# A change to a kernel

A Trainium2 kernel in raw Bass. Each change is traced through the code before it is run; then its result is given, and at the end why.

## The inputs

From the reference program:

~~~python
D_MODEL = 1024
BATCH = 1
SEQ = 256
DEPTH = 2
CHUNK = 64
D_HEAD = 64
QBLOCK = 128
ROPE_THETA = 10000.0
EPS = 1e-6
A_HEADS = 4
A_DV = 2 * D_HEAD
B_HEADS = 8
B_LOOKBACK = 8
B_BAND = (B_LOOKBACK + 1) * CHUNK
B_MAX_REL = 256
B_REL_SIZE = CHUNK + B_MAX_REL
C_HEADS = 4
C_DV = 2 * D_HEAD
N_BRANCH = 3
D_FF = 2816
A_QK = A_HEADS * 2 * D_HEAD
A_V = A_HEADS * A_DV
B_QKV = B_HEADS * D_HEAD
C_QK = C_HEADS * D_HEAD
C_V = C_HEADS * C_DV
SPLITS = (A_QK, A_QK, A_V, B_QKV, B_QKV, B_QKV, C_QK, C_QK, C_V, C_V, N_BRANCH * D_MODEL)
IN_COLS = sum(SPLITS)
DEPTH_2 = 1
GRID_W = 64
CTX_LEN = 256
D_MIX = D_MODEL
F_WIDTH = D_MIX // 4
N_FGROUPS = 4
FGROUP_DIM = F_WIDTH // N_FGROUPS
SSD_WIDTH = D_MIX - F_WIDTH
SSD_HEAD_DIM = 64
SSD_HEADS = SSD_WIDTH // SSD_HEAD_DIM
SSD_GROUPS = 4
HEADS_PER_GROUP = SSD_HEADS // SSD_GROUPS
D_STATE = 128
BC_WIDTH = SSD_GROUPS * D_STATE
CONV_DIM = SSD_WIDTH + 2 * BC_WIDTH
D_CONV = 7
CHUNK_2 = 128
XBC_OFF = F_WIDTH + SSD_WIDTH
def setup_inputs(seed=0):
    out = dict(first_inputs(seed))
    for name, value in second_inputs(seed + 1).items():
        if name != "x":
            out[name + "_2"] = value
    return out
def setup_inputs(seed=0):
    import zlib
    import numpy as np
    out = dict(_drawn_inputs(seed))
    spreads = {}
    factors = {'ffn1_norm': 3.332,
     'a_q_norm': 4.504,
     'a_k_norm': 4.52,
     'a_lambda_q1': 4.159,
     'a_subln': 4.328,
     'b_q_norm': 8.0,
     'b_k_norm': 8.0,
     'c_out_norm': 16.975,
     'ffn2_norm': 4.953,
     'b_ada_2': 13.679,
     'g_post_mix_2': 23.712,
     'g_post_ffn_2': 23.832,
     'conv_b_2': 46.529,
     'd_skip_2': 46.222,
     'g_ssd_2': 23.336,
     'a_lambda_q2': 3.685,
     'b_rel_bias': 3.731,
     'ctx_2': 8.0,
     'c_ctx_2': 7.156,
     'g_pre_mix_2': 7.481,
     'g_pre_ffn_2': 6.224,
     'a_log_2': 3.793}
    for name, (base, spread) in spreads.items():
        noise = np.random.default_rng([zlib.crc32(name.encode()), seed]).standard_normal(out[name].shape)
        drawn = base * np.exp(spread * noise) if base else spread * noise
        out[name] = __import__('jax').numpy.asarray(drawn.astype(out[name].dtype))
    for name, factor in factors.items():
        out[name] = (out[name] * factor).astype(out[name].dtype)
    return out
~~~

## The kernel

This version passes the check below. Parts that the changes do not touch are left out, as marked.

~~~python
import math
from contextlib import ExitStack
import numpy as np
import concourse.bass as bass
from concourse import mybir
F32 = mybir.dt.float32
F32R = mybir.dt.float32r
ALU = mybir.AluOpType
ACT = mybir.ActivationFunctionType
AX = mybir.AxisListType
P = 128
D = 1024
KT = D // P
S = 256
# ... lines 15 to 17 left out
FC = DFF // P
FI = FC // 2
# ... lines 20 to 27 left out
NGATE = 12
# ... lines 29 to 31 left out
LAYER_SLABS = FFN20 + FFN_SLABS
# ... lines 33 to 44 left out
def ada_of(f, i):
    return ADA_FFN * f + i - 2 if f < N_ADA // ADA_FFN and 2 <= i < 2 + ADA_FFN else None
ORDER = (("dt", 0), ("conv", 0), ("uz", 0), ("uz", 1), ("conv", 1), ("conv", 2), ("conv", 3), ("conv", 4), ("conv", 5),
# ... lines 48 to 50 left out
N_CTX = 6
# ... lines 52 to 55 left out
    after = {}
# ... lines 57 to 80 left out
    def done(self, ins):
        self.n += 1
        ins.then_inc(self.sem, 1)
        self.eng.wait_ge(self.sem, self.n)
# ... lines 85 to 100 left out
ROW = 64
NH = 12
NG = 4
XC = 6
# ... lines 105 to 109 left out
RB = 258
def build_program(nc, t):
# ... lines 112 to 132 left out
    ident = sb("ident", [P, P])
    ones = sb("ones", [P, P])
# ... lines 135 to 137 left out
    sel = sb("sel", [P, 32])
# ... lines 139 to 153 left out
    g0 = operand_base()
# ... lines 155 to 169 left out
    score0 = at("score0", [P, 8, P], F32, t0 + 4096)
    sq = at("sq", [P, KT, S], F32, t0)
    for first in (hhi0, g0, a0, c0, t0, base[0]):
# ... lines 173 to 177 left out
    pT = sb("pT", [P, 16, P])
# ... lines 179 to 186 left out
    m_hi = at("m_hi", [P, KT, S], F32R, hhi0)
# ... lines 188 to 268 left out
    ps = ctx.enter_context(nc.psum_tensor("ps", [P, 8, 512], F32))
    ps_flat = ps[:, :, :].rearrange("p b n -> p (b n)")
# ... lines 271 to 281 left out
    x_ready = sem("x_ready")
# ... lines 283 to 288 left out
    gate_scaled, gate_evac, sig_ready, hid_ready, hid_hi_ready, hid_lo_ready = (
        sem(n) for n in ("gate_scaled", "gate_evac", "sig_ready", "hid_ready", "hid_hi_ready", "hid_lo_ready"))
# ... lines 291 to 294 left out
    att_free = sem("att_free")
    gsig_scaled, gsig_done = sem("gsig_scaled"), sem("gsig_done")
# ... lines 297 to 303 left out
    br_evac = sem("br_evac")
# ... lines 305 to 309 left out
    mods_evac, mods_summed, rows_evac = sem("mods_evac"), sem("mods_summed"), sem("rows_evac")
# ... lines 311 to 315 left out
    cdt_done, csums_done, h0_ready = (
        sem(n) for n in ("cdt_done", "csums_done", "h0_ready"))
# ... lines 318 to 336 left out
    NATT = 17
    TA, SA1, SA0, TB, WA, PVA, SB1, SB0, TC, WB1, PVB1, WB0, PVB0, SC, PVC, TYAB, TYC = range(NATT)
# ... lines 339 to 351 left out
    def _(sp):
# ... lines 353 to 364 left out
        for l in range(DEPTH):
            first = l * LAYER_SLABS
            for pos in range(LAYER_SLABS):
# ... lines 368 to 373 left out
                if l == 0 and pos == FFN20 + 8:
                    for dst, src in ((ctxT, "ctx"), (pc, "pc")):
                        sp.dma_start(dst.ap(), t[src]).then_inc(ctx_landed, 16)
                if l == DEPTH - 1 and pos == FFN20 + 8:
                    sp.wait_ge(m_ready, 2 * DEPTH)
                    for dst, src in ((dft_tok, "dft_tok"), (dft_chan, "dft_chan"), (tri, "tri")):
                        sp.dma_start(dst.ap(), t[src]).then_inc(tables_landed, 16)
# ... lines 381 to 388 left out
    def _(pool):
        step = Steps(pool, pool_step)
        def cut_lo(g):
            slot = PLACE[g] % NS
            pool.wait_ge(hi_done[slot], SPLITS[g])
            for c in (slice(0, SLAB // 2), slice(SLAB // 2, SLAB)):
                ins = pool.tensor_tensor(wlo[:, slot, c], raw[:, slot, c], whi[:, slot, c].bitcast(F32), ALU.subtract)
            ins.then_inc(lo_done[slot], 1)
# ... lines 397 to 429 left out
        for j in range(N_CTX):
# ... lines 431 to 433 left out
            for h in range(2):
                c = 2 * j + h
                if 1 <= c <= 10:
                    cols = slice(h * S, (h + 1) * S)
                    dst = cxs_t[:, c - 1, :] if c <= XC else cb_t[:, c - 1 - XC, :]
# ... lines 439 to 451 left out
        for p in range(5, WOUT20):
            for j in (2 * (p - 5), 2 * (p - 5) + 1):
                pool.wait_ge(conv_sig, j + 1)
                dst = xs_t[:, j, :] if j < XC else b_t[:, j - XC, :] if j < 10 else c_t[:, j - 10, :]
                pool.tensor_tensor(dst, pre[:, j % 3, :], cex[:, j % 3, :], ALU.mult).then_inc(conv_silu, 1)
# ... lines 457 to 485 left out
    def _(act):
        step = Steps(act, act_step)
        def cut_hi(g):
            if N_SLABS <= g < CTX0:
                return
            slot = PLACE[g] % NS
            act.wait_ge(landed[slot], 16 * (PLACE[g] // NS + 1))
            act.activation(whi[:, slot, :], raw[:, slot, :], ACT.Copy).then_inc(hi_done[slot], 1)
        def split_piece(n, j):
            if n == 0:
                act.wait_ge(x_landed[j], 16)
            else:
                act.wait_ge(x_ready, 4 * (n - 1) + j + 1)
# ... lines 499 to 507 left out
        def ada_evacuate(a, bank):
            ada_used(act, a)
            at_least(act, mods_summed, a)
            act.activation(ada_rows[:, :], ps[:, bank, 0:256], ACT.Copy).then_inc(rows_evac, 1)
# ... lines 512 to 521 left out
        def ffn(g0, f):
            def gate_sigmoid(i):
                act.wait_ge(gate_scaled, f * FI + i + 1)
                sigmoid(t_exp[:, :]).then_inc(sig_ready, 1)
            def hidden_hi(i):
                act.wait_ge(hid_ready, f * FI + i + 1)
                if i >= 2:
                    slab_used(act, g0 + down_at(i - 2))
                act.activation(hid_hi[i % 2][:, :, :], t_hid[:, :], ACT.Copy).then_inc(hid_hi_ready, 1)
            def ctx_half(j):
                return slice(S if j == 0 else 0, S if j == N_CTX - 1 else 2 * S)
            def ctx_conv(i):
                bank = 6 - 2 * (i % 2)
# ... lines 535 to 537 left out
                if j is not None:
                    cols = slice(0, S if j == N_CTX - 1 else 2 * S)
                    slab_used(act, CTX0 + j)
                    at_least(act, cconv_low, j - 1)
                    if j == 2:
                        act.wait_ge(cdt_done, 1)
                    act.activation(cpre[:, j % 2, cols], ps[:, bank, cols], ACT.Copy).then_inc(cpre_evac, 1)
# ... lines 545 to 554 left out
                if i == 8:
                    act.wait_ge(csums_done, 1)
                    act.activation(tail_c, ps[:, bank, 0:48], ACT.Exp).then_inc(tail_ready, 1)
            def ctx_tokens(i):
                bank = 6 - 2 * (i % 2)
# ... lines 560 to 563 left out
                for h in range(2):
                    c = 2 * j + h
                    if 1 <= c <= 10:
                        q = c - 1 if c <= XC else c - 1 - XC
# ... lines 568 to 573 stand in the diff
                act.wait_ge(cmod_ready, 1)
                slab_used(act, g0 - 1)
# ... lines 576 to 582 stand in the diff
                    ada_evacuate(ada_of(f, i), 6 - 2 * (i % 2))
                gate_sigmoid(i)
                if f == 2 and i == 1:
# ... lines 586 to 590 left out
                cut_hi(g0 + 3 * i + 3)
# ... lines 592 to 594 left out
                cut_hi(g0 + 3 * i + 4)
                if i < FI - 1:
                    cut_hi(g0 + 3 * i + 5)
        act.wait_ge(gains_landed, 16)
        act.dma_start(cvec[:, :], t["cvec"]).then_inc(cvec_landed, 16)
        act.dma_start(ones[:, :], t["ones"]).then_inc(ones_landed, 16)
        for dst, src in ((ident, "ident"), (rope_cos, "rope_cos"),
                         (rope_sin, "rope_sin"), (decay, "decay")):
            act.dma_start(dst.ap(), t[src]).then_inc(const_landed, 16)
# ... lines 604 to 608 left out
        for l in range(DEPTH):
# ... lines 610 to 639 left out
            def head_squares(qk, dst, g):
                act.wait_ge(proj_evac, NGRP * l + g)
                act.activation(dst, qk[:, :, :, :].rearrange("p t c n -> p (t c n)"), ACT.Square).then_inc(head_sq, 1)
            def small_rsqrt(k, width):
                act.wait_ge(stats_ready, 4 * l + k + 1)
# ... lines 645 to 653 stand in the diff
                    ins = act.activation(score[:, h, :], score[:, h, :], ACT.Exp,
                                         bias=small[:, 128 + 8 * k + h:129 + 8 * k + h],
                                         accum_out=small[:, 160 + 8 * k + h:161 + 8 * k + h])
                ins.then_inc(exps_ready, 1)
            def gate_exp(k):
                act.wait_ge(gsig_scaled, NGATE * l + k + 1)
# ... lines 660 to 668 left out
            small_rsqrt(0, 32)
            group(2)
            cut_hi(m + 8)
            cut_hi(m + 9)
            group(3)
# ... lines 674 to 683 stand in the diff
            cut_hi(m + 15)
            exps(0, score1)
            group(6)
            cut_hi(m + 16)
            cut_hi(m + 17)
            exps(1, score0)
            group(7)
            evacuate(TB, qkT[:, :, :], 2048)
# ... lines 692 to 694 left out
            evacuate(WA, pT[:, 0:12, :], 1536)
            cut_hi(m + 20)
            cut_hi(m + 21)
            evacuate(PVA, y_a[:, :, :], 1024)
# ... lines 699 to 703 left out
            evacuate(TC, qkT[:, 0:4, :], 1024)
            cut_hi(m + 24)
            exps(3, score0)
            small_rsqrt(2, 8)
# ... lines 708 to 710 left out
            evacuate(WB1, pT[:, :, :], 2048)
            cut_hi(m + 26)
            gate_exp(4)
# ... lines 714 to 720 stand in the diff
            cut_hi(m + 29)
            gate_exp(7)
            cut_hi(m + 30)
            evacuate(PVC, y_c[:, :, :], 1024)
            gate_exp(8)
            small_rsqrt(3, 8)
            cut_hi(m + 31)
            act.wait_ge(att_full, l * NATT + TYAB + 1)
            act.activation(yT_hi[:, 0:8, :], ps_flat[:, 2048:4096], ACT.Copy).then_inc(yT_hi_ready, 1)
# ... lines 730 to 737 left out
            act.activation(yT_hi[:, 8:12, :], ps_flat[:, 2048:3072], ACT.Copy).then_inc(yT_hi_ready, 1)
            cut_hi(m + 36)
            cut_hi(m + 37)
            for half in range(2):
                act.wait_ge(m_ready, 2 * l + half + 1)
                act.activation(m_hi[:, 4 * half:4 * half + 4, :], merged[:, 4 * half:4 * half + 4, :],
                               ACT.Copy).then_inc(m_hi_ready, 1)
                cut_hi(m + 38 + half)
# ... lines 746 to 762 left out
        for j in range(4):
            act.wait_ge(x_ready, 4 * NF3 - 3 + j)
# ... lines 765 to 793 left out
        def tokens(q):
            act.wait_ge(tok_done, q + 1)
            dst = xs_tok[:, :, 2 * q * P:(2 * q + 2) * P] if q < 3 else b_tok[:, :, 2 * (q - 3) * P:(2 * q - 4) * P]
            act.activation(dst.rearrange("p t (c n) -> p c t n", n=P), ps[:, 6, :].rearrange("p (c t n) -> p c t n", t=ST, n=P),
                           ACT.Copy).then_inc(tok_ready, 1)
# ... lines 799 to 805 left out
        for c, (kind, j) in enumerate(ORDER):
            if c == 6:
                act.wait_ge(dft1_done, 1)
                act.activation(w1[:, :, :], ps_flat[:, 2048:3072], ACT.Copy).then_inc(w1_ready, 1)
# ... lines 810 to 816 left out
            if kind == "dt":
                wait_chunk(act, c)
                act.activation(dtT[0:24, :], ps[0:24, c % 4, 0:S], ACT.Copy).then_inc(dtT_ready, 1)
# ... lines 820 to 827 left out
            else:
                wait_chunk(act, c)
                dst = u_t[:, j, :] if j < 2 else z_t[:, j - 2, :]
                act.activation(dst, ps[:, c % 4, 0:S], ACT.Copy).then_inc(uz_evac, 1)
            if c == 7:
                act.wait_ge(dft2_done, 1)
                act.activation(u_t[:, :, :], ps[:, 6, :], ACT.Copy).then_inc(dft_ready, 1)
# ... lines 835 to 843 left out
        act.activation(hhi[:, 0:2, :], u_t[:, :, :], ACT.Copy).then_inc(ycat_hi_ready, 1)
# ... lines 845 to 848 left out
        for j in range(1, 4):
            act.wait_ge(y_normed, j)
            act.activation(hhi[:, 2 * j:2 * j + 2, :], z_t[:, 2 * j - 2:2 * j, :], ACT.Copy).then_inc(ycat_hi_ready, 1)
# ... lines 852 to 876 left out
    def _(pe):
# ... lines 878 to 881 left out
        def ada(a, bank):
# ... lines 883 to 886 left out
            for j in range(2):
                for kk in range(4):
                    k = 4 * j + kk
                    ins = pe.matmul(ps[32 * kk:32 * kk + 32, bank, 0:256], c_pad[:, k, :], raw[:, slot, k * 256:(k + 1) * 256],
                                    start=(j == 0), stop=(j == 1), tile_position=(0, 32 * kk))
            ins.then_inc(used[slot], 1)
        def ada_sum(a, bank):
            pe.wait_ge(rows_evac, a + 1)
            cols = ada_rows[:, :].rearrange("p (m s n) -> p m s n", m=2, s=4)
            for q in range(4):
# ... lines 897 to 902 stand in the diff
            w_hi, w_lo = (w[:, slot, b * P:(b + 1) * P] for w in (whi, wlo))
            pe.matmul(out, w_hi, hi, start=start, stop=False, skip_group_check=skip)
            pe.matmul(out, w_lo, hi, start=False, stop=False, skip_group_check=skip)
            return pe.matmul(out, w_hi, lo, start=False, stop=stop, skip_group_check=skip)
        def token_sums(n, token_major):
            bank = 6 if token_major else 7
# ... lines 909 to 911 left out
            for k in range(2):
                ins = pe.matmul(ps[:, bank, 0:S], ones[:, :], sq[:, k, :], start=(k == 0), stop=(k == 1))
            if token_major:
                for tt in range(ST):
                    for k in range(2):
                        ins = pe.matmul(ps[:, bank, S + tt:S + tt + 1], sq[:, k, tt * P:(tt + 1) * P],
                                        ones[:, 0:1], start=(k == 0), stop=(k == 1))
            ins.then_inc(ssum_done, 1)
        def ffn(g0, f, n, h_hi, h_lo):
            def chunk(g, bank):
                slot = weights(g)
                for c in range(2):
                    for k in range(KT):
                        ins = block3(ps[:, bank, c * S:(c + 1) * S], slot, c * KT + k, h_hi[:, k, :],
                                     h_lo[:, k, :], start=(k == 0), stop=(k == KT - 1))
                ins.then_inc(used[slot], 1)
            def down(i):
                slot = weights(g0 + down_at(i))
                pe.wait_ge(hid_lo_ready, f * FI + i + 1)
# ... lines 931 to 937 left out
            def ctx_first(i):
                bank = 6 - 2 * (i % 2)
                j = ctx_of(f, i)
                if j is not None:
# ... lines 942 to 944 left out
                    for c in range(1 if j == N_CTX - 1 else 2):
                        for k in range(KT):
                            ins = block3(ps[:, bank, c * S:(c + 1) * S], slot, c * KT + k, hhi[:, k, :], hlo[:, k, :],
                                         start=(k == 0), stop=(k == KT - 1))
                    ins.then_inc(used[slot], 1)
                if i == 8:
# ... lines 951 to 953 left out
                    sums = (((GT, dAc[0][:, f_]), (ones[:, :], dAc[1][:, f_])), ((LT, dAc[0][:, b_]),),
                            ((GT, dAc[1][:, f_]),), ((LT, dAc[1][:, b_]), (ones[:, :], dAc[0][:, b_])))
                    for q, terms in enumerate(sums):
                        for t_, (lhs, rhs) in enumerate(terms):
                            ins = pe.matmul(ps[:, bank, 12 * q:12 * q + 12], lhs, rhs, start=(t_ == 0), stop=(t_ == len(terms) - 1))
                    ins.then_inc(csums_done, 1)
            def ctx_second(i):
                bank = 6 - 2 * (i % 2)
                if i == 3:
                    pe.wait_ge(cpre_evac, 2)
# ... lines 964 to 970 stand in the diff
                    if i == 8:
                        pe.wait_ge(tail_ready, 1)
                    pe.wait_ge(cconv_silu, j + 1)
                    for h in range(2):
                        c = 2 * j + h
                        if 1 <= c <= 10:
                            src = cxs_t[:, c - 1, :] if c <= XC else cb_t[:, c - 1 - XC, :]
                            for tt in range(ST):
                                ins = pe.transpose(ps[:, bank, h * S + tt * P:h * S + (tt + 1) * P],
                                                   src[:, tt * P:(tt + 1) * P], ident[:, :])
                    ins.then_inc(ctok_done, 1)
            def ctx_evacuated(i):
                if ctx_of(f, i) is not None:
# ... lines 984 to 988 left out
            at_least(pe, gate_evac, f * FI)
            at_least(pe, hid_ready, f * FI)
            for j in range(4):
                pe.wait_ge(h_lo_ready, 4 * n + j + 1)
                for half in range(2):
                    slot = weights(g0 + half) if j == 0 else PLACE[g0 + half] % NS
                    for c in range(2):
                        for k in (2 * j, 2 * j + 1):
                            ins = block3(ps[:, 4 + half, c * S:(c + 1) * S], slot, c * KT + k, h_hi[:, k, :], h_lo[:, k, :],
# ... lines 998 to 1000 left out
            if f == 2:
                pe.wait_ge(csq_ready, 1)
                for k in range(2):
                    ins = pe.matmul(ps[:, 7, S:2 * S], ones[:, :], csq[:, k, :], start=(k == 0), stop=(k == 1))
# ... lines 1005 to 1022 stand in the diff
                if i >= 2:
                    pe.wait_ge(hid_ready, f * FI + i - 1)
                elif n < NF3:
                    pe.wait_ge(var_ready, n + 1)
# ... lines 1027 to 1034 stand in the diff
            slot = weights(g0 + down_at(FI - 1))
            pe.wait_ge(hid_lo_ready, f * FI + FI)
            hi, lo = hid_hi[(FI - 1) % 2], hid_lo[(FI - 1) % 2]
            for m in range(KT):
                for k in range(2):
                    ins = block3(ps[:, m // 2, (m % 2) * S:(m % 2 + 1) * S], slot, k * KT + m,
# ... lines 1041 to 1044 left out
        for l in range(DEPTH):
# ... lines 1046 to 1048 left out
            def group(g):
                if g >= 2:
                    pe.wait_ge(proj_evac, NGRP * l + g - 1)
                for half in range(2):
                    slot = weights(m + PROJ0 + 2 * g + half)
                    for kk in range(4):
                        k = 4 * half + kk
# ... lines 1056 to 1063 left out
                            ins = pe.matmul(out, h_lo, w_hi, start=False, stop=(k == KT - 1))
                    ins.then_inc(used[slot], 1)
                if g == 0:
# ... lines 1067 to 1075 stand in the diff
                for j in range(4):
                    for par in range(2):
                        rows = slice(64 * par, 64 * par + 64)
                        c = 2048 + (4 * par + j) * width
# ... lines 1080 to 1092 stand in the diff
                                     h1lo[:, kk, :], start=(kk == 0), stop=(kk == KT - 1))
                ins.then_inc(used[slot], 1)
            def q_and_k(qk, heads_per_tile_cols):
                return [qk[:, tt, part, c * P:(c + 1) * P] for part in range(2)
                        for c in range(heads_per_tile_cols) for tt in range(ST)]
            def values(h):
                cols = slice(h * P, (h + 1) * P)
                pe.matmul(ps[:, 5, cols], pT[:, 3 * h, :], vA[:, 0, cols], start=True, stop=False)
                pe.matmul(ps[:, 5, cols], pT[:, 3 * h + 1, :], vA[:, 1, cols], start=False, stop=True)
                return pe.matmul(ps[:, 4, cols], pT[:, 3 * h + 2, :], vA[:, 0, cols], start=True, stop=True)
# ... lines 1103 to 1109 left out
            stage(TA)
# ... lines 1111 to 1113 left out
            stage(SA1)
            scores(SA1, S)
            group(6)
            stage(SA0)
            scores(SA0, P)
            group(7)
            stage(TB)
# ... lines 1121 to 1123 left out
            stage(WA)
            pe.wait_ge(w_ready, l + 1)
            transposes(WA, [src for h in range(AH)
                            for src in (score1[:, h, 0:P], score1[:, h, P:S], score0[:, h, :])])
            gate_slab(0)
            stage(PVA)
# ... lines 1130 to 1132 left out
            stage(SB1)
            scores(SB1, S)
            gate_slab(1)
            stage(SB0)
            scores(SB0, P)
            gate_slab(2)
# ... lines 1139 to 1145 stand in the diff
            transposes(WB1, [score1[:, p, kt * P:(kt + 1) * P] for p in range(8) for kt in range(2)])
            gate_slab(5)
            stage(PVB1)
            for p in range(8):
                for kt in range(2):
# ... lines 1151 to 1159 stand in the diff
                ins = pe.matmul(ps[:, 4, b_head(p)], pT[:, p, :], vB[:, 0, b_head(p)], start=True, stop=True)
            ins.then_inc(att_full, 1)
            gate_slab(7)
            stage(SC)
# ... lines 1164 to 1172 left out
            gate_slab(8)
            stage(PVC)
            for h in range(CH):
                cols = slice(h * P, (h + 1) * P)
                pe.matmul(ps[:, 4, cols], pTC[:, h, 0, 0:P], vC[:, 0, cols], start=True, stop=True)
                for kt in range(2):
                    ins = pe.matmul(ps[:, 5, cols], pTC[:, h, kt, P:S], vC[:, kt, cols],
                                    start=(kt == 0), stop=(kt == 1))
            ins.then_inc(att_full, 1)
            gate_slab(9)
# ... lines 1183 to 1193 stand in the diff
                if q == 4:
                    stage(NATT)
# ... lines 1196 to 1203 stand in the diff
                                     start=(k == 0), stop=(k == 3))
                ins.then_inc(used[slot], 1)
            def wout(q, half):
                slot = weights(m + WOUT0 + q) if half == 0 else PLACE[m + WOUT0 + q] % NS
# ... lines 1208 to 1214 stand in the diff
            wout(0, 0)
            wout(1, 0)
            wout(0, 1)
# ... lines 1218 to 1223 left out
        def sums2(k, count, bank, src, waits):
            for j in range(count):
                if j % 2 == 0:
                    pe.wait_ge(sq2_ready, waits[j // 2])
                ins = pe.matmul(ps[:, bank, 0:S], ones[:, :], src[:, j, :], start=(j == 0), stop=(j == count - 1))
            ins.then_inc(sum2_done, 1)
        b2 = BLOCK2_0
        pe.wait_ge(x_ready, 4 * NF3 - 3)
        sums2(0, KT, 0, sq[:, :, :], [1, 2, 3, 4])
        def state(d, g, bank, pairs):
            for j, (lhs, rhs) in enumerate(pairs):
                ins = pe.matmul(ps[:, bank + 2 * d + g // 2, (g % 2) * S:(g % 2) * S + 192], lhs[:, g * P:(g + 1) * P],
                                rhs[:, g * 192:(g + 1) * 192], start=(j == 0), stop=(j == len(pairs) - 1))
            return ins
        pe.wait_ge(hid_ready, 2 * DEPTH * FI)
# ... lines 1239 to 1249 left out
        for j in range(4):
            pe.wait_ge(hx_lo_ready, j + 1)
            if j == 0:
                pe.wait_ge(var2_ready, 1)
                pe.wait_ge(x_ready, 4 * NF3)
# ... lines 1255 to 1261 left out
        def projection(c):
            slot = weights(b2 + c // 2)
            before, j = ORDER[c - 4]
            pe.wait_ge({"dt": dtT_ready, "conv": conv_ready, "uz": uz_evac}[before], j + 1)
# ... lines 1266 to 1380 left out
        def wout(q, first, last):
            slot = weights(b2 + WOUT20 + q) if first == 0 else PLACE[b2 + WOUT20 + q] % NS
            for c in range(2):
                for k in range(first, last):
                    if q == 0 and c == 0 and k % 2 == 0:
                        pe.wait_ge(ycat_lo_ready, k // 2 + 1)
                    ins = block3(ps[:, 4 + q, c * S:(c + 1) * S], slot, c * KT + k, hhi[:, k, :], hlo[:, k, :],
# ... lines 1388 to 1403 left out
    def _(dve):
        step = Steps(dve, dve_step)
        done = step.done
# ... lines 1407 to 1416 stand in the diff
            slot = PLACE[g] % NS
            dve.wait_ge(hi_done[slot], SPLITS[g])
            tt_(wlo[:, slot, :], raw[:, slot, :], whi[:, slot, :].bitcast(F32), ALU.subtract).then_inc(lo_done[slot], 1)
        def token_scale(n, width):
            bank = 6 if width == RB else 7
            dve.wait_ge(ssum_done, n + 1)
            dve.tensor_scalar(var[:, 0:width], ps[:, bank, 0:width], 1.0 / D, EPS, ALU.mult, ALU.add)\
# ... lines 1424 to 1427 left out
        def mods_out(a, bank):
            dve.wait_ge(mods_summed, a + 1)
            done(dve.transpose(ada_turned[:, :], ps[:, bank, 256:320]))
            dve.tensor_copy(mods_raw[:, 2 * a:2 * a + 2, :],
                            ada_turned[:, :].rearrange("p (m n) -> p m n", m=2)[:, :, 0:2]).then_inc(mods_evac, 1)
# ... lines 1433 to 1447 left out
        def add_ffn(g0, f):
            def update(j):
# ... lines 1450 to 1453 left out
                x2 = xT[:, 2 * j:2 * j + 2, :].rearrange("p a b -> p (a b)")
                dve.scalar_tensor_tensor(x2, ps[:, j, :], 0.5, x2, ALU.mult, ALU.add).then_inc(x_ready, 1)
# ... lines 1456 to 1460 left out
        def modulation(first, last):
            m = slice(first, last)
            dve.wait_ge(ctx_landed, 32)
            dve.wait_ge(mods_evac, last // 2)
# ... lines 1465 to 1470 left out
        def dt_plus(v):
            dve.wait_ge(dt_exp, v + 1)
            dve.tensor_scalar(dabs[v], du[v], 1.0, None, ALU.add).then_inc(dt_u, 1)
# ... lines 1474 to 1487 left out
        def ctx_conv(j, h):
            c = 2 * j + h
            if 1 <= c <= 10:
                q = c - 1
                cols = slice(h * S, (h + 1) * S)
                dve.wait_ge(cpre_evac, j + 1)
                at_least(dve, cconv_silu, j - 1)
                src, dst = cpre[:, j % 2, cols], cpost[:, j % 2, cols]
                done(dve.tensor_scalar(dst, src, conv_w[:, q, mid:mid + 1], conv_b[:, q:q + 1], ALU.mult, ALU.add))
                for d in (-3, -2, -1, 1, 2, 3):
                    lo, hi = max(0, -d), S - max(0, d)
                    done(dve.scalar_tensor_tensor(dst[:, lo:hi], src[:, lo + d:hi + d], conv_w[:, q, mid + d:mid + d + 1],
                                                  dst[:, lo:hi], ALU.mult, ALU.add))
                ins = dve.tensor_scalar(ccex[:, j % 2, cols], dst, LOWEST, None, ALU.max)
                if h == 1 or c == 10:
                    ins.then_inc(cconv_low, 1)
        def ffn(g0, f):
            r2b = rscale[:, 0:S].unsqueeze(1).to_broadcast([P, 2, S])
            pair = "p (a b) -> p a b"
            def gate(i):
                bank = 4 + 2 * (i % 2)
                slab_used(dve, g0 + 3 * i - 1 if i else g0)
                tt_(t_gate[:, :].rearrange(pair, a=2), ps[:, bank, :].rearrange(pair, a=2), r2b, ALU.mult)\
                    .then_inc(gate_evac, 1)
                dve.wait_ge(gate_evac, f * FI + i + 1)
                dve.tensor_scalar(t_exp[:, :], t_gate[:, :], LOWEST, None, ALU.max).then_inc(gate_scaled, 1)
                done(tt_(t_up[:, :].rearrange(pair, a=2), t_gate[:, :].rearrange(pair, a=2), r2b, ALU.mult))
            def up(i):
                bank = 5 + 2 * (i % 2)
                dve.wait_ge(sig_ready, f * FI + i + 1)
                done(tt_(t_up[:, :], t_up[:, :], t_exp[:, :], ALU.mult))
                slab_used(dve, g0 + 3 * i if i else g0 + 1)
                tt_(t_hid[:, :], ps[:, bank, :], t_up[:, :], ALU.mult).then_inc(hid_ready, 1)
            def hidden_lo(i):
                dve.wait_ge(hid_hi_ready, f * FI + i + 1)
                tt_(hid_lo[i % 2][:, :, :].rearrange("p a b -> p (a b)"), t_hid[:, :],
# ... lines 1524 to 1531 stand in the diff
                cut_lo(g0 + 3 * i + 2)
                if f == 3 and 0 <= i - 3 < N_CTX:
                    ctx_conv(i - 3, 0)
                up(i)
# ... lines 1536 to 1543 stand in the diff
                else:
                    hidden_lo(i)
                    cut_lo(g0 + 3 * i + 3)
                if f == 3 and 0 <= i - 3 < N_CTX:
                    ctx_conv(i - 3, 1)
                cut_lo(g0 + 3 * i + 4)
                if f == 2 and i == 2:
                    modulation(0, 2 * KT)
                    done(dve.tensor_scalar(amix[:, :, :], mods[:, KT:2 * KT, :], 1.0, None, ALU.add))
# ... lines 1553 to 1555 left out
                if f == 2 and i == 4:
                    dve.wait_ge(cnorm_ready, 1)
                    for k in range(KT):
                        ins = dve.tensor_scalar(ctxT[:, k, :], ctxT[:, k, :], amix[:, k, 1:2], mods[:, k, 1:2], ALU.mult, ALU.add)
# ... lines 1560 to 1582 left out
        for l in range(DEPTH):
# ... lines 1584 to 1590 left out
            if l == 1:
                dve.wait_ge(csum_done, 1)
                dve.tensor_scalar(cvar[:, :], ps[:, 7, S:2 * S], 1.0 / D, EPS, ALU.mult, ALU.add).then_inc(cvar_ready, 1)
            if l == 0:
# ... lines 1595 to 1601 left out
                tt_(sel[:, :], sel[:, :], ident[:, 96:128], ALU.add).then_inc(c_ready, 1)
# ... lines 1603 to 1617 left out
            dve.tensor_reduce(lam_v, prod, AX.X, ALU.add).then_inc(lam_ready, 1)
# ... lines 1619 to 1630 left out
            def small_rsqrt(k, width, scale):
                dve.wait_ge(step.sem, step.n)
                dve.tensor_scalar(small[:, 0:width], small[:, 0:width], scale, EPS, ALU.mult, ALU.add)\
                   .then_inc(stats_ready, 1)
                dve.wait_ge(stats_rsq, 4 * l + k + 1)
                done(newton(small[:, 0:width], small[:, 32:32 + width], small[:, 64:64 + width],
                            small[:, 96:96 + width]))
# ... lines 1638 to 1677 left out
            def score_max(k, stage, score, keys, bias):
                dve.wait_ge(att_full, l * NATT + stage + 1)
# ... lines 1680 to 1684 left out
                ins.then_inc(att_free, 1)
                dve.wait_ge(att_free, l * NATT + stage + 1)
# ... lines 1687 to 1725 left out
            def gate_scale(k):
# ... lines 1727 to 1730 left out
                dve.tensor_scalar(g, g, LOWEST, None, ALU.max).then_inc(gsig_scaled, 1)
# ... lines 1732 to 1738 left out
            dve.wait_ge(att_free, l * NATT + PVA + 1)
# ... lines 1740 to 1748 left out
            def b_out(stage, tt, r):
                dve.wait_ge(att_full, l * NATT + stage + 1)
                split_h = "p (j c d) -> p j c d"
                inv = small[:, r:r + 8].rearrange("p (c j) -> p j c", c=2).unsqueeze(3).to_broadcast([P, 4, 2, HD])
                tt_(y_b[:, tt, :].rearrange(split_h, j=4, c=2), ps[:, 4, :].rearrange(split_h, j=4, c=2),
                    inv, ALU.mult).then_inc(att_free, 1)
# ... lines 1755 to 1777 left out
            ins.then_inc(att_free, 1)
# ... lines 1779 to 1781 left out
            dve.wait_ge(att_free, l * NATT + PVC + 1)
# ... lines 1783 to 1788 left out
            def transposed_lo(j, a, b):
                dve.wait_ge(yT_hi_ready, 2 * l + j + 1)
                tt_(yT_lo[:, a:b, :].rearrange("p a b -> p (a b)"), ps_flat[:, 2048:2048 + (b - a) * S],
                    yT_hi[:, a:b, :].rearrange("p a b -> p (a b)").bitcast(F32), ALU.subtract)\
                    .then_inc(att_free, 1)
# ... lines 1794 to 1797 left out
            cut_lo(m + 32)
            cut_lo(m + 33)
            dve.wait_ge(gsig_done, NGATE * (l + 1))
# ... lines 1801 to 1807 stand in the diff
                    tt_(mg, part, g, ALU.mult).then_inc(br_evac, 1)
                else:
                    tt_(g, part, g, ALU.mult).then_inc(br_evac, 1)
                    dve.wait_ge(br_evac, 6 * l + q + 1)
                    ins = tt_(mg, mg, g, ALU.add)
# ... lines 1813 to 1820 left out
                if q >= 4:
                    dve.wait_ge(m_hi_ready, 2 * l + half + 1)
                    c = slice(4 * half, 4 * half + 4)
                    tt_(m_lo[:, c, :], merged[:, c, :], m_hi[:, c, :].bitcast(F32), ALU.subtract)\
                        .then_inc(m_lo_ready, 1)
            cut_lo(m + 38)
            cut_lo(m + 39)
            wout0 = l * LAYER_SLABS + WOUT0
# ... lines 1829 to 1835 stand in the diff
            cut_lo(m)
            low(n + 2, 0)
            low(n + 2, 1)
# ... lines 1839 to 1848 left out
        update = add_ffn(DEPTH * LAYER_SLABS - FFN_SLABS, 2 * DEPTH - 1)
        for j in range(4):
            update(j)
        def norm2_start(k, bank, channels):
            dve.wait_ge(sum2_done, k + 1)
            dve.tensor_scalar(var2[:, :], ps[:, bank, 0:S], 1.0 / channels, EPS, ALU.mult, ALU.add).then_inc(var2_ready, 1)
# ... lines 1855 to 1857 left out
        def norm2(k, bank, channels):
            norm2_start(k, bank, channels)
# ... lines 1860 to 1883 left out
        def conv(j):
            dve.wait_ge(base_ready, j + 1)
            src, dst = (v.rearrange("p (r n) -> p r n", n=ROW)
# ... lines 1887 to 1978 left out
        def gated_add(banks, gate, signal):
            for j in range(4):
# ... lines 1981 to 1984 left out
                x2 = xT[:, 2 * j:2 * j + 2, :]
                tt_(x2, x2, gated[:, 2 * j:2 * j + 2, :], ALU.add).then_inc(signal, 1)
# ... lines 1987 to 2107 left out
~~~

## The check

Each version is built for the chip and then run in the instruction-level simulator with its race detector on. The run must end, and the outputs must be finite and agree with the reference within bounds. A version can fail by a data race, a semaphore race, a deadlock, NaN or inf, wrong values, a read of memory that it has not written, or a refusal by the build. The simulator fills memory that was never written with NaN and refuses most reads of bytes that still belong to an earlier tile. The race detector takes semaphore waits and drains, with what follows from them, as order. Queue order serves between TensorE's matmuls and transposes, except in the row-tile case below; on another engine it does not order a compute instruction's write after an earlier compute instruction's read, whatever the distance. It also counts as data races, when nothing orders them, two engines on one PSUM bank and 32-partition quadrant, reads included; two matmuls from different row tiles of one tiling mode into one bank and quadrant; and two Pool instructions in which different Q7 cores both read or both write the same 16 partitions, the cores being counted from each operand's start partition. A wait on an engine's compute instruction covers its earlier compute instructions. Most reads of SBUF or PSUM bytes last written under another tensor's name are refused, padding included.

## Change 1, to the kernel above

~~~diff
--- before.py
+++ after.py
@@ -568,6 +568,7 @@
                         dst = (cxs_tok if c <= XC else cb_tok)[:, :, q * P:(q + 1) * P]
                         ins = act.activation(dst, ps[:, bank, h * S:(h + 1) * S].rearrange("p (t n) -> p t n", n=P), ACT.Copy)
                 ins.then_inc(ctok_ready, 1)
+            cut_hi(g0 + 4)
             gate_sigmoid(0)
             hidden_hi(0)
             if f == 3:
@@ -576,7 +577,6 @@
                 for j in range(4):
                     c = slice(2 * j, 2 * j + 2)
                     act.activation(hhi[:, c, :], ctxT[:, c, :], ACT.Copy).then_inc(hc_hi_ready, 1)
-            cut_hi(g0 + 4)
             cut_hi(g0 + 5)
             for i in range(1, FI):
                 if ada_of(f, i) is not None:
@@ -645,9 +645,9 @@
                 step.done(act.activation(small[:, 32:32 + width], small[:, 0:width], ACT.Ln))
                 act.activation(small[:, 32:32 + width], small[:, 32:32 + width], ACT.Exp,
                                scale=-0.5).then_inc(stats_rsq, 1)
-            def evacuate(stage, dst, banks):
+            def evacuate(stage, dst, banks, first=2048):
                 act.wait_ge(att_full, l * NATT + stage + 1)
-                act.activation(dst, ps_flat[:, 2048:2048 + banks], ACT.Copy).then_inc(att_free, 1)
+                act.activation(dst, ps_flat[:, first:first + banks], ACT.Copy).then_inc(att_free, 1)
             def exps(k, score):
                 act.wait_ge(max_ready, 4 * l + k + 1)
                 for h in range(8):
@@ -674,10 +674,10 @@
             head_squares(qkB, sqB[:, :, :].rearrange("p a b -> p (a b)"), 4)
             cut_hi(m + 10)
             cut_hi(m + 11)
+            small_rsqrt(1, 32)
             group(4)
             evacuate(TA, qkT[:, :, :], 2048)
             cut_hi(m + 12)
-            small_rsqrt(1, 32)
             cut_hi(m + 13)
             group(5)
             cut_hi(m + 14)
@@ -714,7 +714,7 @@
             cut_hi(m + 27)
             act.wait_ge(cg_low, l + 1)
             sigmoid(tmp[:, 0, :]).then_inc(cg_sig, 1)
-            evacuate(WB0, pT[:, 0:8, :], 1024)
+            evacuate(WB0, pT[:, 0:8, :], 1024, 2560)
             gate_exp(5)
             cut_hi(m + 28)
             gate_exp(6)
@@ -897,6 +897,12 @@
                 ins = pe.matmul(ps[32 * q:32 * q + 32, bank, 256:320].rearrange("p (m n) -> p m n", m=2), sel[:, :],
                                 cols[:, :, q, :], start=True, stop=True, tile_position=(0, 32 * q))
             ins.then_inc(mods_summed, 1)
+        def settle(bank):
+            cols = ones[:, :].rearrange("p (m s n) -> p m s n", m=2, s=2)
+            for q in range(4):
+                ins = pe.matmul(ps[32 * q:32 * q + 32, bank, 256:320].rearrange("p (m n) -> p m n", m=2), sel[:, :],
+                                cols[:, :, q % 2, :], start=True, stop=True, tile_position=(0, 32 * q))
+            return ins
         LE, GE, GT, LT = (tri[:, j, :] for j in range(4))
         dAc, dAx = ([dA[v][:, 24 * i:24 * i + 24] for i in range(2)] for v in range(2))
         def block3(out, slot, b, hi, lo, start, stop, skip=False):
@@ -964,7 +970,7 @@
                     for tt in range(ST):
                         ins = pe.transpose(ps[:, bank, 24 * tt:24 * tt + 24], cpre[0:24, 0, tt * P:(tt + 1) * P],
                                            ident[0:24, 0:24])
-                    ins.then_inc(cdt_done, 1)
+                    settle(bank).then_inc(cdt_done, 1)
                 j = i - 5
                 if 0 <= j < N_CTX:
                     pe.wait_ge(cpre_evac, min(i - 1, N_CTX))
@@ -1005,18 +1011,25 @@
                 ins.then_inc(csum_done, 1)
             if n < NF3:
                 token_sums(n, False)
+            if f > 0:
+                settle(6)
             for i in range(1, FI):
                 if i >= 2:
                     pe.wait_ge(gate_evac, f * FI + i - 1)
                     if ada_of(f, i - 1) is not None:
-                        pe.wait_ge(mods_evac, ada_of(f, i - 1) + 1)
+                        pe.wait_ge(rows_evac, ada_of(f, i - 1) + 1)
+                    if ada_of(f, i - 2) is not None:
+                        pe.wait_ge(mods_evac, ada_of(f, i - 2) + 1)
                     if f == 3:
                         ctx_evacuated(i - 1)
                 chunk(g0 + 3 * i - 1, 4 + 2 * (i % 2))
-                a = ada_of(f, i)
+                a, before = ada_of(f, i), ada_of(f, i - 1)
+                if a is not None or before is not None:
+                    pe.wait_ge(gate_evac, f * FI + i)
                 if a is not None:
-                    pe.wait_ge(gate_evac, f * FI + i)
                     ada(a, 6 - 2 * (i % 2))
+                if before is not None:
+                    ada_sum(before, 6 - 2 * (i % 2))
                 if f == 3:
                     pe.wait_ge(gate_evac, f * FI + i)
                     ctx_first(i)
@@ -1027,8 +1040,6 @@
                     if f == 2:
                         pe.wait_ge(cvar_ready, 1)
                 chunk(g0 + 3 * i, 5 + 2 * (i % 2))
-                if a is not None:
-                    ada_sum(a, 6 - 2 * (i % 2))
                 if f == 3:
                     ctx_second(i)
                 down(i - 1)
@@ -1067,9 +1078,9 @@
                     token_sums(n + 1, True)
             def stage(k):
                 at_least(pe, att_free, l * NATT + k)
-            def transposes(k, tiles):
+            def transposes(k, tiles, first=2048):
                 for j, tile in enumerate(tiles):
-                    ins = pe.transpose(ps_flat[:, 2048 + j * P:2048 + (j + 1) * P], tile, ident[:, :])
+                    ins = pe.transpose(ps_flat[:, first + j * P:first + (j + 1) * P], tile, ident[:, :])
                 ins.then_inc(att_full, 1)
             def scores(k, width):
                 tt = 1 if width == S else 0
@@ -1080,13 +1091,15 @@
                         ins = pe.matmul(ps_flat[:, c:c + width], qkT[rows, j, tt * P:(tt + 1) * P],
                                         qkT[rows, 4 + j, 0:width], start=True, stop=True)
                 ins.then_inc(att_full, 1)
-            def gate_slab(k):
+            def gate_slab(k, settled=False):
                 bank = (k + 2) % 4
                 if k < 4:
                     pe.wait_ge(proj_evac, NGRP * l + (8 if k < 2 else 9))
                 else:
                     pe.wait_ge(gsig_scaled, NGATE * l + k - 3)
                 slot = weights(m + GATE0 + k)
+                if settled:
+                    settle(bank)
                 for c in range(2):
                     for kk in range(KT):
                         ins = block3(ps[:, bank, c * S:(c + 1) * S], slot, c * KT + kk, h1hi[:, kk, :],
@@ -1139,7 +1152,7 @@
             stage(TC)
             pe.wait_ge(qk_ready, 3 * l + 3)
             transposes(TC, q_and_k(qkC, 2))
-            gate_slab(3)
+            gate_slab(3, True)
             gate_slab(4)
             stage(WB1)
             pe.wait_ge(exps_ready, 4 * l + 3)
@@ -1151,9 +1164,9 @@
                     ins = pe.matmul(ps[:, 4, b_head(p)], pT[:, 2 * p + kt, :], vB[:, kt, b_head(p)],
                                     start=(kt == 0), stop=(kt == 1))
             ins.then_inc(att_full, 1)
-            stage(WB0)
+            stage(PVB1)
             pe.wait_ge(exps_ready, 4 * l + 4)
-            transposes(WB0, [score0[:, p, :] for p in range(8)])
+            transposes(WB0, [score0[:, p, :] for p in range(8)], 2560)
             gate_slab(6)
             stage(PVB0)
             for p in range(8):
@@ -1183,11 +1196,13 @@
             stage(TYAB)
             pe.wait_ge(y_ready, 3 * l + 2)
             transposes(TYAB, [y[:, tt, c * P:(c + 1) * P] for y in (y_a, y_b) for c in range(4) for tt in range(ST)])
-            gate_slab(10)
+            gate_slab(10, True)
             gate_slab(11)
             stage(TYC)
-            pe.wait_ge(gsig_scaled, NGATE * l + NGATE)
+            pe.wait_ge(gsig_scaled, NGATE * l + NGATE - 2)
             for q in range(6):
+                if q == 1:
+                    pe.wait_ge(gsig_scaled, NGATE * l + NGATE)
                 if q == 3:
                     pe.wait_ge(y_ready, 3 * l + 3)
                     transposes(TYC, [y_c[:, tt, c * P:(c + 1) * P] for c in range(4) for tt in range(ST)])
@@ -1196,8 +1211,10 @@
                 if q >= 2:
                     pe.wait_ge(br_evac, 6 * l + q - 1)
                 slot = weights(m + BR0 + q)
+                if q == 3:
+                    settle(2)
                 for mm in range(4):
-                    c = (q % 2) * 1024 + mm * S
+                    c = (1 - q % 2) * 1024 + mm * S
                     for k in range(4):
                         kk = 4 * (q // 2) + k
                         ins = block3(ps_flat[:, c:c + S], slot, mm * 4 + k, yT_hi[:, kk, :], yT_lo[:, kk, :],
@@ -1208,7 +1225,7 @@
                 pe.wait_ge(m_lo_ready, 2 * l + half + 1)
                 for c in range(2):
                     for k in range(4 * half, 4 * half + 4):
-                        ins = block3(ps[:, q, c * S:(c + 1) * S], slot, c * KT + k, m_hi[:, k, :],
+                        ins = block3(ps[:, (q + 2) % 4, c * S:(c + 1) * S], slot, c * KT + k, m_hi[:, k, :],
                                      m_lo[:, k, :], start=(c == 0 and k == 0), stop=(k == KT - 1), skip=True)
                 if half == 1:
                     ins.then_inc(used[slot], 1)
@@ -1407,10 +1424,9 @@
         def tt_(out, a, b, op):
             return dve.tensor_tensor(out, a, b, op)
         def newton(v, r0, s, out):
-            done(tt_(s, r0, r0, ALU.mult))
+            done(dve.scalar_tensor_tensor(s, r0, -0.5, r0, ALU.mult, ALU.mult))
             done(tt_(s, s, v, ALU.mult))
-            done(dve.tensor_scalar(s, s, -0.5, 1.5, ALU.mult, ALU.add))
-            return tt_(out, r0, s, ALU.mult)
+            return dve.scalar_tensor_tensor(out, s, 1.5, r0, ALU.add, ALU.mult)
         def cut_lo(g):
             if N_SLABS <= g < CTX0:
                 return
@@ -1524,8 +1540,8 @@
                     hid_hi[i % 2][:, :, :].rearrange("p a b -> p (a b)").bitcast(F32),
                     ALU.subtract).then_inc(hid_lo_ready, 1)
             gate(0)
+            cut_lo(g0 + 4)
             up(0)
-            cut_lo(g0 + 4)
             hidden_lo(0)
             for i in range(1, FI):
                 gate(i)
@@ -1536,8 +1552,8 @@
                 if f == 3 and i == 3:
                     dve.wait_ge(cdt_done, 1)
                     dt_value(0, ps[:, 4, 0:48])
-                if ada_of(f, i) is not None:
-                    mods_out(ada_of(f, i), 6 - 2 * (i % 2))
+                if ada_of(f, i - 1) is not None:
+                    mods_out(ada_of(f, i - 1), 6 - 2 * (i % 2))
                 if i < FI - 1:
                     cut_lo(g0 + 3 * i + 3)
                     hidden_lo(i)
@@ -1801,7 +1817,7 @@
             for q in range(6):
                 branch, half = q // 2, q % 2
                 slab_used(dve, m + BR0 - PROJ0 + q)
-                part = ps_flat[:, half * 1024:(half + 1) * 1024]
+                part = ps_flat[:, (1 - half) * 1024:(2 - half) * 1024]
                 g = gate_sig[:, branch * KT + 4 * half:branch * KT + 4 * half + 4, :].rearrange("p a b -> p (a b)")
                 mg = merged[:, 4 * half:4 * half + 4, :].rearrange("p a b -> p (a b)")
                 if branch == 0:
@@ -1829,7 +1845,7 @@
             def add_mixer(j):
                 slab_used(dve, wout0 + j)
                 x2 = xT[:, 2 * j:2 * j + 2, :].rearrange("p a b -> p (a b)")
-                tt_(x2, x2, ps[:, j, :], ALU.add).then_inc(x_ready, 1)
+                tt_(x2, x2, ps[:, (j + 2) % 4, :], ALU.add).then_inc(x_ready, 1)
             m = l * LAYER_SLABS + FFN20
             add_mixer(0)
             add_mixer(1)
~~~

### Trace

1. The hunks in order.
 - ACT `ffn`: `cut_hi(g0 + 4)` moves ahead of `gate_sigmoid(0)` (whi, hi_done).
 - ACT `evacuate` gains `first`. `small_rsqrt(1, 32)` moves before `group(4)`. WB0 is evacuated from float 2560, banks 5 and 6.
 - PE: new `settle(bank)`, writing columns 256:320 of one bank from `sel` and `ones`.
 - `ctx_second`: `cdt_done` is attached to `settle(4)`.
 - PE `ffn`: `settle(6)` for f > 0; `ada_sum` is delayed one trip, with new rows_evac, mods_evac and gate_evac waits.
 - `transposes` gains `first`; `gate_slab` gains `settled` (slabs 3 and 10).
 - WB0 waits on stage PVB1 and writes banks 5 and 6.
 - Branches: halves swap banks, the gsig wait is split, `settle(2)` appears at q == 3, and wout goes to bank (q + 2) % 4.
 - DVE: `newton` is refactored, `cut_lo(g0 + 4)` comes earlier, `mods_out` is delayed a trip, and branch part and `add_mixer` banks are swapped.

2. Early cuts. Can `cut_lo(g0 + 4)` before `up(0)` hang? It needs hi_done, from ACT's `cut_hi(g0 + 4)`, now ahead of `gate_sigmoid(0)`. That needs only `landed`. The slabs g0 to g0+3 are consumed by chunks of trips 0 and 1, whose printed waits never need `up(0)`. No cycle appears.

3. `small_rsqrt(1, 32)` on ACT waits `stats_ready >= 4l + 2`. The DVE lines between its group evacuations and that increment are left out, as is ACT `group`. Nothing printed makes that increment depend on ACT's `group(4)`.

4. `newton`: s = -0.5·r0², times v, then (s + 1.5)·r0. This equals the old r0·(1.5 - 0.5·v·r0²). Every dependent pair still has `done`, and the scalar operands are immediates. Values hold.

5. Delayed `ada_sum`, at trip i = 3: `ada(a)` writes bank 4 columns 0:256, then `ada_sum(a-1)` writes bank 4 columns 256:320. ACT reads bank 4 only after `at_least(act, mods_summed, a)`, so the sum of a-1 has finished. DVE `mods_out(a-1, 4)` also starts on mods_summed >= a: can it meet ACT's read of the same bank and quadrants? It follows `up(i)`, which waits `sig_ready >= f*FI + i + 1`; ACT issues that sigmoid after `ada_evacuate` of the same trip, and the wait covers earlier ACT work. Ordered.
 At trip 4 the chunk writes bank 4. It waits `rows_evac` for trip 3's ada and `mods_evac` for `ada_of(f, i - 2)`, precisely the sum placed in bank 4 at trip 3. At trip 2 there is no sum. After the last ada trip one more trip runs the remaining sum and `mods_out`. The rows wait and the single `ada_rows` buffer agree: overwriting row set a needs sum a-1.

6. `settle(6)` at f > 0: could DVE still read a late sum in bank 6 from the preceding FFN? PE has waited `h_lo_ready >= 4n + 4`. Those low parts come from DVE on x updated after the FFN loop, so after `mods_out`. Bank 6's chunk would follow immediately anyway. `settle(4)` in `ctx_second` at i = 3 comes after `cpre_evac >= 2`, so ACT has left bank 4; DVE reads 0:48 only after `cdt_done`, and the settle touches 256:320. `sel` and `ones` already serve earlier matmuls. Both are clean.

7. WB0: stage values are PVB1 = 10 and WB0 = 11. With `stage(PVB1)`, att_free >= 17l + 10 shows WB1 evacuated. Eight transposes cover 2560 to 3584, banks 5 and 6; DVE `b_out` may still read bank 4. Disjoint banks. ACT writes pT only after att_full 12, which follows the PVB1 matmuls that read pT. The ACT and DVE increments of att_free may come in either order, but `stage(PVB0)` needs 12, meaning both. No printed wait asks for 11.

8. `gate_slab(3, True)` settles bank 1, and `gate_slab(10, True)` settles bank 0. Each is the slab's own target, after the same gate waits, and the first real matmul restarts the columns. Fine.

9. Branch bank swap, q = 0: c starts at 1024, banks 2 and 3. Gates 8 and 9 lay there; `gsig_scaled >= 12l + 10` covers them. q = 1: banks 0 and 1, gates 10 and 11, covered by 12l + 12. q = 2: banks 2 and 3 again, wait `br_evac >= 6l + 1`, part 0 consumed. DVE reads `(1 - half) * 1024`, matching. wout(0) and wout(1) go to banks 2 and 3, whose last owner is q = 4, and `m_lo_ready` for half 0 follows its read. `add_mixer` uses the same mapping.

10. `settle(2)` at q == 3. Who owns bank 2 then? q = 2 filled floats 1024:2048, banks 2 and 3, and signalled `used[slot]`. DVE waits `slab_used(dve, m + BR0 - PROJ0 + q)` and reads `ps_flat[:, 1024:2048]` in `tt_(g, part, g, ALU.mult).then_inc(br_evac, 1)`; that read makes br_evac 6l + 3. PE at q = 3 waits `br_evac >= 6l + q - 1 = 6l + 2`, which covers parts 0 and 1 only. Then `settle(2)` writes bank 2 columns 256:320, all four quadrants, inside part 2.

11. Does another wait cover that read? `y_ready >= 3l + 3` concerns y_c, produced for the transposes; its increment is in left-out lines. `weights` of slab BR0 + 3 needs its cuts; DVE cuts m + 32 and m + 33 before the loop, while the intermediate cuts are unprinted. The explicit br_evac guard is sized for banks 0 and 1, the target of q = 3. `stage(NATT)` applies only at q == 4. Nothing printed orders the settle after DVE's third read. The Trainium skill's PSUM page says that a TensorE write and a VectorE read on one bank and quadrant collide even at different columns. Here the columns overlap too, so values would also suffer if the settle lands first.

12. Steps 2 to 9 show ordered accesses where the lines are printed. The fault met first should be `settle(2)` overwriting q = 2's unread product in bank 2 while DVE reads it. The race detector should report that before any comparison of values. The remaining doubt is an unseen wait among the omitted lines.

Verdict before the run: it fails with a data race (chance of passing: 7 in 100).

### Result

The version failed with a data race.

~~~text
PsumBankConflict: PSUM bank conflict (core 0): DVE READ(ps) and the earlier PE WRITE(ps) both use PSUM bank 2, partitions 0-31, and nothing orders them: the earlier instruction is PE instruction #3037 and engine DVE is only synchronized with PE instructions through #3028.
Prior Instruction I-6201 :  PE Matmult wait:S[slab_lo_done4]>=13 out=[dt.float32@ps_set+1280:[[4096, 32], [1, 64]]] in=[dt.float32@ones_57_set:[[128, 128], [64, 2], [1, 32]], dt.float32@sel_61_set:[[32, 128], [1, 32]]] start_tensor_calc=True stop_tensor_calc=True tile_size=(128, 32) tile_position=(0, 0) 
Current Instruction I-17320 : DVE TensorTensor wait:S[slab_used3]>=15 out=[dt.float32@gate_sig_75_set+2048:[[6144, 128], [1, 1024]]] in=[dt.float32@ps_set+1024:[[4096, 128], [1, 1024]], dt.float32@gate_sig_75_set+2048:[[6144, 128], [1, 1024]]] op=AluOpType.mult  update:S[br_evac]++1
~~~

## Trying a fix

Steps 10 and 11 found it. `ps_set+1280` is bank 2, column 256, from `settle(2)`; the DVE read at 1024, into `gate_sig` at 2048, is q = 2. A repair can settle a bank already released: bank 0, q = 3's own target, which the existing `br_evac` wait covers.

~~~diff
--- before.py
+++ after.py
@@ -1213,5 +1213,5 @@
                 slot = weights(m + BR0 + q)
                 if q == 3:
-                    settle(2)
+                    settle(0)
                 for mm in range(4):
                     c = (1 - q % 2) * 1024 + mm * S
~~~

At q = 3 the product starts at float 0, and `br_evac >= 6l + 2` shows that DVE has finished q = 1 in banks 0 and 1. Bank 0 is then free, and the real matmuls rewrite columns 256:320 with a fresh start. No count or wait changes. The remaining risk is a fault that this one hid, in a later `settle`, the delayed `ada_sum` or the swapped output banks; the printed waits appear to order them. Chance of passing: 90 in 100.

The patched version passed the check.

The pass confirms, for the check, that `settle(0)` at q == 3 is ordered and that no other fault in the change stops this build; the patched version was not run on a chip. The patch cures the fault: it adds no wait and keeps the filler matmuls, the swapped banks and the split `gsig_scaled` wait, giving up only the settle's choice of bank 2. Changing the bank was not the only repair: by the printed lines, a wait for `br_evac >= 6l + 3` before `settle(2)` would also order it after the third read, at the price of one more wait; that version was not run. The other hunks passed together, and no run tested one alone.

## Why change 1 failed

The deciding rule is the check's: two engines on one PSUM bank and 32-partition quadrant need an order. A chip would be harmed too: the Trainium skill's PSUM page reports a collision error and wrong reads when the two overlap in time. Before the change, PE's matmuls for slab q == 3 wrote only the two banks of q = 1, whose reads its `br_evac` wait covered.

The trace in hindsight. The forecast was right, by the real cause. Step 10 decided it, comparing the 6l + 2 that PE awaits with the 6l + 3 that q = 2's read produces; step 11 then looked for another covering wait. Step 3 rests on left-out DVE and ACT lines; step 2 on slab placement (`PLACE`, `NS`) that is not printed; step 6, on `cpre_evac`, partly on left-out context lines. The result settles step 12's doubt about an unseen wait: the message gives the settle's write as the earlier of the two, so no wait held PE until that DVE read, and DVE was synchronised with PE only through #3028, while the settle is #3037. The pass of the patched version settles, for the check, the remaining hunks taken together.

To carry over. When filler matmuls are inserted into a loop that alternates PSUM banks, check that some wait orders them after every earlier use of their bank by another engine. Here the printed `br_evac` wait did so for the banks of q = 3's own product, and not for those of the trip before.
